# A change to a kernel

A Trainium2 kernel in raw Bass. Each change is traced through the code before it is run; then its result is given, and at the end why.

## The inputs

From the reference program:

~~~python
D_MODEL = 1024
BATCH = 1
SEQ = 512
DEPTH = 2
HEAD_DIM = 64
N_HEADS = D_MODEL // HEAD_DIM
N_MIXERS = 4
GROUP_HEADS = N_HEADS // N_MIXERS
GROUP_WIDTH = GROUP_HEADS * HEAD_DIM
D_FF = 4 * D_MODEL
NORM_EPS = 1e-6
Q_BLOCK = 128
NEG_INF = -1e30
FORCE = 1e30
TINY = 1e-30
N_BUCKETS = 32
MAX_DISTANCE = 128
N_BIAS_HEADS = 3 * GROUP_HEADS
MOBA_BLOCK = 256
MOBA_TOPK = 3
MOBA_Q_CHUNK = 64
NSA_KV_DIM = HEAD_DIM
CMP_LEN = 32
CMP_STRIDE = 16
CMP_HIDDEN = 256
SLC_LEN = 64
SLC_TOPN = 4
WINDOW = 512
DIFF_HALF = HEAD_DIM // 2
SPLIT_SIZES = ((GROUP_WIDTH,) * 3
               + (GROUP_WIDTH,) * 3
               + (GROUP_WIDTH,)
               + (NSA_KV_DIM,) * 6
               + (3 * GROUP_HEADS,)
               + (GROUP_WIDTH,) * 3)
D_IN = sum(SPLIT_SIZES)
D_FF_2 = 2816
D_POOL = 256
POOL_WINDOWS = (2, 4, 8, 16)
POOL_GROUP = D_POOL // len(POOL_WINDOWS)
D_CONV = 256
CONV_WIDTH = 3
NA_HEADS = 8
NA_HEAD_DIM = 64
D_NA = NA_HEADS * NA_HEAD_DIM
def setup_inputs(seed=0):
    out = dict(first_inputs(seed))
    for name, value in second_inputs(seed + 1).items():
        if name != "x":
            out[name + "_2"] = value
    return out
def setup_inputs(seed=0):
    import zlib
    import numpy as np
    out = dict(_drawn_inputs(seed))
    spreads = {}
    factors = {'cmp_pos_k': 23.094,
     'cmp_pos_v': 3.044,
     'diff_lambda': 15.2,
     'pool_scale_2': 3.249,
     'rpb_2': 64.0}
    for name, (base, spread) in spreads.items():
        noise = np.random.default_rng([zlib.crc32(name.encode()), seed]).standard_normal(out[name].shape)
        drawn = base * np.exp(spread * noise) if base else spread * noise
        out[name] = jnp.asarray(drawn.astype(out[name].dtype))
    for name, factor in factors.items():
        out[name] = (out[name] * factor).astype(out[name].dtype)
    return out
~~~

## The kernel

This version passes the check below. Parts that the changes do not touch are left out, as marked.

~~~python
import math
from collections import namedtuple
from contextlib import ExitStack
import numpy as np
import concourse.bass as bass
from concourse import mybir
ALU = mybir.AluOpType
ACT = mybir.ActivationFunctionType
AX = mybir.AxisListType
F32 = mybir.dt.float32
F32R = mybir.dt.float32r
P = 128
DEPTH = 2
SEQ = 512
D_MODEL = 1024
NT = SEQ // P
NC = D_MODEL // P
HEAD = 64
HEADS = 4
# ... lines 20 to 27 left out
N_BUCKETS, MAX_DISTANCE = 32, 128
CMP_LEN, CMP_STRIDE, CMP_HIDDEN = 32, 16, 256
# ... lines 30 to 33 left out
DIFF_HALF = HEAD // 2
# ... lines 35 to 44 left out
NA_TILES = ((0, 2), (0, 3), (1, 3), (2, 2))
# ... lines 46 to 48 left out
NA_BIAS = GRID_H * (NA_REACH + 2 * NA_EDGE)
# ... lines 50 to 54 left out
SLOTS = 4
BLOCKS_AT = 12 * SEQ
PIECE = NC * P
# ... lines 58 to 60 left out
ROUND_MLP = ROUND_OUT + R_OUT
R_PART1 = R_UP + R_DOWN
ROUNDS1 = ROUND_MLP + PARTS1 * R_PART1
# ... lines 64 to 142 left out
    at, out = 0, {}
# ... lines 144 to 147 left out
CONST, CONST_W = columns(ident=P, ones=P, neg_rows=12, head_ones=P, strict=SEQ, cover=N_SLC, past=NT * N_SLC,
# ... lines 149 to 152 left out
def emit(nc, x_in, weights, const_in, bucket_in, par1_in, par2_in, table_in, rpb_in, out):
    with ExitStack() as ctx:
        def sb(name, shape, dtype=F32):
            return ctx.enter_context(nc.sbuf_tensor(name, shape, dtype))
        def sem(name):
            return ctx.enter_context(nc.semaphore(name))
        bias_rows = nc.dram_tensor("bias_rows", (12, SEQ + P), F32, kind="Internal").ap()
        bias_scratch = nc.dram_tensor("bias_scratch", (12, P, SEQ + P), F32, kind="Internal").ap()
        xT = sb("xT", [P, NC, SEQ])
# ... lines 162 to 169 left out
        const = sb("const", [P, CONST_W])
# ... lines 171 to 177 left out
            blkH = blocks_ctx.enter_context(nc.sbuf_tensor("blkH", [P, CMP_LEN + 1, HEAD], F32R))
# ... lines 179 to 182 left out
        big = sb("big", [P, 32 * SEQ])
# ... lines 184 to 191 left out
        ident, ones = c("ident"), c("ones")
        space = big[:, :].rearrange("p (f s) -> p f s", s=SEQ)
# ... lines 194 to 214 left out
        pair_bias = cut(2 * NA_BIAS).rearrange("p (h k) -> p h k", h=2)
# ... lines 216 to 229 left out
        stage_bias = [pair_bias[:, :, 0:SEQ], mixT[:, 0:2, :], None, None,
                      side[:, 1:3, :], pair_bias[:, :, 0:SEQ], side[:, 1:3, :], pair_bias[:, :, 0:SEQ]]
        t5_nsa = mixT[:, 0:4, :]
        logits = [score, pair_bias[:, :, 0:SEQ]]
# ... lines 234 to 241 left out
        bucket = score[:, :, :].rearrange("p b s -> p (b s)")[0:N_BUCKETS + 1, 0:SEQ + P]
        vec = probT[:, :, :].rearrange("p b s -> p (b s)")[0:12, 0:SEQ + P]
        squares = space[:, 16:16 + NC, :]
        evac = space[:, 24:26, :]
        raw = space[:, 26:28, :]
        chunk_squares = space[:, 28:30, :]
        stat = rows[:, 1, :]
        square_sum, variance = space[:, 30, :], space[:, 31, :]
        last_square = space[:, 30, :]
# ... lines 251 to 263 left out
        cmax, csum = bit(NT * HEADS), bit(NT * HEADS)
# ... lines 265 to 268 left out
        h1v = sb("h1v", [P, 2, HEADS, CMP_PAD])
        vc_diag = sb("vc_diag", [P, GROUP])
        cmp_bias = sb("cmp_bias", [P, NT, HEADS, CMP_PAD])
        cmp_mask = sb("cmp_mask", [P, NT, HEADS, CMP_PAD])
        pc = sb("pc", [P, NT, HEADS, CMP_PAD])
        pcg = sb("pcg", [P, NT, HEADS, CMP_PAD])
# ... lines 275 to 277 left out
        tab33 = sb("tab33", [N_BUCKETS + 1, 12])
        def bank(name):
            return ctx.enter_context(nc.psum_tensor(name, [P, SEQ], F32))
        acc = [bank("acc0"), bank("acc1")]
        scp = [bank("score0"), bank("score1")]
        trp = [bank("trans0"), bank("trans1")]
        outp, spare = bank("outp"), bank("spare")
        w_loaded = [sem(f"w_loaded{s}") for s in range(SLOTS)]
# ... lines 286 to 292 stand in the diff
        last_squared = sem("last_squared")
        centre_summed, centre_ready, centre_out, first_centred = (
            sem("centre_summed"), sem("centre_ready"), sem("centre_out"), sem("first_centred"))
        squares_added, ln_total, mean_squared, var_ready = (
            sem("squares_added"), sem("ln_total"), sem("mean_squared"), sem("var_ready"))
        hid_ready, relu_ready = sem("hid_ready"), sem("relu_ready")
# ... lines 299 to 306 stand in the diff
        stat_ready, ln_stat_ready = sem("stat_ready"), sem("ln_stat_ready")
        ln_summed, ln_squared, ln_var, ln_rstd, ln_scaled = (
            sem("ln_summed"), sem("ln_squared"), sem("ln_var"), sem("ln_rstd"), sem("ln_scaled"))
        lam_dots, lam_exps = sem("lam_dots"), sem("lam_exps")
        v_ready = sem("v_ready")
# ... lines 312 to 332 left out
        def big_pad(n, wide):
            return big[:, n * wide:(n + 1) * wide]
        block = ctx.enter_context(nc.Block())
        def settle(eng, *waits):
            waits = [(s, eng.compute_val(value)) for s, value in waits]
            eng.wait_ge(const_loaded, 16)
            for s, value in waits:
                eng.wait_ge(s, value)
        def begin(eng, stage):
# ... lines 342 to 363 stand in the diff
            for n, r_gu in zip(PARTS2, R_GU):
                ffn += [(r_gu, PIECE), (R_DOWN, n * P)]
            runs = ffn + [(NA_PIECES // SLOTS + R_OUT, PIECE)] + ffn
            layer_size = sum(k * SLOTS * P * w for k, w in runs)
            with sp.Fori(0, DEPTH) as layer:
                at, rounds = DEPTH * ROUNDS1 * SLOTS * size, ROUND_B2
                for k, w in runs:
                    with sp.Fori(0, k) as r:
                        for s in range(SLOTS):
                            piece(layer * layer_size + r * (SLOTS * P * w) + (at + s * P * w), w, s,
# ... lines 374 to 376 left out
            for s in range(SLOTS):
                last = DEPTH * (ROUNDS1 * SLOTS * size + layer_size)
                piece(last + s * size, PIECE, s, (ROUND_B2 + DEPTH * ROUNDS2 - 1) * SLOTS + s + 1)
        @block.tensor
        def _(pe):
# ... lines 382 to 391 left out
            def group(j, rnd, gp, n=NC, hi=opH, lo=opL, ready=None):
                pe.wait_ge(evacuated[j % 2], gp + j // 2)
                product(j, rnd, acc[j % 2], n, hi, lo, ready)
# ... lines 395 to 401 left out
            def first_groups(n, rnd, gp, banks):
                for j in range(2):
                    pe.wait_ge(evacuated[j], gp)
                pe.wait_ge(split_done, rnd * SLOTS + len(banks))
                for k in range(NC):
                    pe.wait_ge(op_hi, n * NC + (k + 1))
                    w = slice(k * P, (k + 1) * P)
                    for j, bank in enumerate(banks):
                        pe.matmul(bank[:, :], wH[:, j, w], opH[:, k, :], start=k == 0, stop=False)
                        pe.matmul(bank[:, :], wL[:, j, w], opH[:, k, :], start=False, stop=False)
                for j, bank in enumerate(banks):
                    for k in range(NC):
                        pe.wait_ge(op_lo, n * NC + (k + 1))
                        mm = pe.matmul(bank[:, :], wH[:, j, k * P:(k + 1) * P], opL[:, k, :],
                                       start=False, stop=k == NC - 1)
                    mm.then_inc(pieces_done, 1)
            def centred_group(d, rounds, gp, n, hi, lo, m):
                rnd, slot, accum = rounds + d // SLOTS, d % SLOTS, acc[d % 2][:, :]
                pe.wait_ge(evacuated[d % 2], gp + d // 2)
                pe.wait_ge(split_done, rnd * SLOTS + (slot + 1))
                for k in range(n):
# ... lines 423 to 426 left out
                    if d == 2 and k == n - 4:
                        pe.wait_ge(evacuated[0], gp + 1)
                        pe.matmul(scp[0][:, :], ones, xT[:, 0, :], start=True, stop=True).then_inc(centre_summed, 1)
# ... lines 430 to 434 left out
            def keep_warm(rnd, count):
                pe.wait_ge(split_done, rnd * SLOTS + 1)
                for _ in range(count):
                    pe.matmul(spare[:, :], wH[:, 0, 0:P], wH[:, 0, 0:SEQ], start=True, stop=True)
            def norm(n, rnd):
                keep_warm(rnd, 12)
                settle(pe, (stat_ready, n))
                pe.matmul(scp[0][:, :], ones, stat, start=True, stop=True).then_inc(summed, 1)
                keep_warm(rnd, 13)
                finish(pe, pe_end)
            def layer_norm(m, rnd):
                keep_warm(rnd, 8)
                settle(pe, (ln_total, m * 2 + 1))
                pe.matmul(scp[0][:, :], ones, stat, start=True, stop=True).then_inc(ln_summed, 1)
                settle(pe, (ln_total, m * 2 + 2))
                pe.matmul(scp[1][:, :], ones, square_sum, start=True, stop=True).then_inc(ln_var, 1)
# ... lines 451 to 465 left out
            def attention(layer):
                at = layer * MAPS1
                done, gp = layer * (ROUNDS1 * SLOTS), layer * GPS1 + GP_SETUP
                def open_piece(name):
                    m = A_BANK[name]
                    pe.wait_ge(evacuated[m % 2], gp + m // 2)
                    pe.wait_ge(split_done, done + (A_AT[name] + 1))
                    return A_AT[name] % SLOTS, acc[m % 2][:, :]
                def piece(name):
                    slot, to = open_piece(name)
                    for k in range(NC):
                        mm = three(to, slot, slice(k * P, (k + 1) * P), k, k == 0, k == NC - 1)
                        if k == NC - 1:
                            mm.then_inc(pieces_done, 1)
                        if k in (2, 5, NC - 1):
                            yield
# ... lines 482 to 484 left out
                def landed(name):
                    m = A_BANK[name]
                    pe.wait_ge(evacuated[m % 2], gp + (m // 2 + 1))
# ... lines 488 to 570 left out
                def scores(u):
# ... lines 572 to 579 left out
                    for b in range(2):
# ... lines 581 to 584 left out
                        else:
                            q, k, _ = cores[x.stage - 2]
                            first = HEAD * x.part + DIFF_HALF * b if x.kind == "diff" else HEAD * b
# ... lines 588 to 630 left out
                def out_group(d, order, first_block, first_piece, m):
                    pe.wait_ge(evacuated[m % 2], gp + m // 2)
# ... lines 633 to 681 left out
            def na_piece(layer, n):
                pe.wait_ge(evacuated[n % 2], layer * GPS2 + (GP_B2 + GP_NA + n // 2))
# ... lines 684 to 699 left out
            def neighbourhood(layer):
# ... lines 701 to 704 left out
                def scores(u):
# ... lines 706 to 708 left out
                    if t == 0:
                        for name in (f"q{pair}", f"k{pair}"):
                            pe.wait_ge(evacuated[NA_AT[name] % 2], gp + (NA_AT[name] // 2 + 1))
# ... lines 712 to 726 left out
                def values(u):
# ... lines 728 to 735 left out
                    for j in range(n):
                        for hh in range(2):
                            mm = pe.matmul(outp[HEAD * hh:HEAD * (hh + 1), t * P:(t + 1) * P], v_head(hh, v)(k0 + j),
# ... lines 739 to 744 left out
                first_groups(layer * SPLITS2 + SPLIT_B2, layer * ROUNDS2 + (ROUND_B2 + ROUND_NA), gp, acc)
# ... lines 746 to 760 left out
                for i in range(2):
                    settle(pe, (pooled, layer * 2 + i + 1))
                    for g in range(2):
                        mm = pe.matmul(half_of(scp[i], g)[:, :], half_of(p2("pool_w"), g)[:, i * HEAD:(i + 1) * HEAD],
# ... lines 765 to 767 left out
            def ffn(split, rounds, gps, hids, m):
                for part, (r_gu, n) in enumerate(zip(R_GU, PARTS2)):
                    if part == 0:
                        first_groups(split, rounds, gps, acc + trp[0:1])
                        product(SLOTS - 1, rounds, trp[1])
                    with pe.Fori(1 if part == 0 else 0, r_gu) as r:
# ... lines 774 to 776 left out
                            if d < 2:
                                group(d, rounds + r_gu, gps + n, n, hidH, hidL,
                                      (lambda k: (hid_ready, hids + k + 1)) if d == 0 else None)
                            else:
                                centred_group(d, rounds + r_gu, gps + n, n, hidH, hidL, m)
# ... lines 782 to 806 stand in the diff
                attention(layer)
                rounds, gps = layer * ROUNDS1 + ROUND_MLP, layer * GPS1 + (GP_SETUP + GP_MLP)
                group(0, rounds, gps, NC, scaledH, scaledL, lambda k: (scaled_lo, layer * NC + (k + 1)))
                settle(pe, (stat_ready, layer * 2 + 1))
                pe.matmul(scp[0][:, :], ones, stat, start=True, stop=True).then_inc(summed, 1)
                for j in range(1, SLOTS):
                    group(j, rounds, gps, NC, scaledH, scaledL)
                with pe.Fori(1, R_UP) as r:
                    four(r + rounds, r * 2 + gps, NC, scaledH, scaledL)
                down(rounds + R_UP, gps + PART // 2, layer * (PARTS1 * PART), PART)
                with pe.Fori(1, PARTS1) as part:
                    rounds = layer * ROUNDS1 + part * R_PART1 + ROUND_MLP
                    gps = layer * GPS1 + part * GP_PART1 + (GP_SETUP + GP_MLP)
                    with pe.Fori(0, R_UP) as r:
                        four(r + rounds, r * 2 + gps, NC, scaledH, scaledL)
                    down(rounds + R_UP, gps + PART // 2, layer * (PARTS1 * PART) + part * PART, PART)
                norm(layer * 2 + 2, layer * ROUNDS1 + ROUNDS1)
            with pe.Fori(0, DEPTH) as layer:
# ... lines 825 to 830 left out
                first_groups(layer * SPLITS2 + (SPLIT_B2 + 1), rounds + ROUND_OUT2, gps + GP_OUT2, acc)
# ... lines 832 to 838 left out
            for n in range(2 * NT):
                t, half = n // 2, n % 2
                if n >= 2:
                    pe.wait_ge(out_copied, n - 1)
                for k in range(NC // 2):
                    mm = pe.transpose(acc[n % 2][:, k * P:(k + 1) * P],
                                      xT[:, half * NC // 2 + k, t * P:(t + 1) * P], ident)
                mm.then_inc(out_turned, 1)
        @block.scalar
        def _(act):
            def copy(to, src, scale=1.0):
                return act.activation(to, src, ACT.Copy, scale=scale)
# ... lines 851 to 854 left out
            def op_high(src, k, n=None):
                if n is not None:
                    act.wait_ge(op_raw, n * NC + k + 1)
                copy(opH[:, k, :], src[:, k, :]).then_inc(op_hi, 1)
            def norm(n):
                act.wait_ge(summed, n + 1)
                power(rows[:, 0, :], scp[0][:, :], 1.0 / D_MODEL, eps_norm, rstd_ready)
# ... lines 862 to 864 left out
            def centred_squares(m, gp):
                act.wait_ge(centre_summed, m + 1)
                copy(centre_row[:, :], scp[0][0:1, :], -1.0 / P).then_inc(centre_ready, 1)
                for k in range(NC):
                    if k < 2:
                        act.wait_ge(first_centred, m + 1)
                    else:
                        settle(act, (evacuated[k % 2], gp + (k // 2 + 1)), (squares_added, m * (NC - 1) + (k - 1)))
                    act.activation(chunk_squares[:, k % 2, :], xT[:, k, :], ACT.Square).then_inc(ln_squared, 1)
            def layer_norm(m, at, which):
                act.wait_ge(ln_summed, m + 1)
                act.activation(variance, scp[0][:, :], ACT.Square, scale=1.0 / D_MODEL).then_inc(mean_squared, 1)
# ... lines 877 to 879 left out
                for k in range(NC):
                    act.wait_ge(ln_scaled, m * NC + k + 1)
                    act.activation(opH[:, k, :], xT[:, k, :], ACT.Identity, bias=biases[k]).then_inc(op_hi, 1)
                for k in range(NC):
                    act.wait_ge(op_lo, at * NC + k + 1)
                    act.activation(xT[:, k, :], xT[:, k, :], ACT.Identity, bias=biases[k])
                finish(act, act_end)
            def load_t5(to, head, heads, loaded):
                act.dma_start(to, bass.AP(bias_scratch.tensor, head * (P * (SEQ + P)) + (P - 1),
                                          [[SEQ + P - 1, P], [P * (SEQ + P), heads], [1, SEQ]])
                              ).then_inc(loaded, 16)
            def load_stage_bias(stage):
                first = {0: HEADS, 4: 2 * HEADS, 6: 0}[stage // 2 * 2]
                load_t5(stage_bias[stage], first + stage % 2 * 2, 2, bias_loaded[stage])
            def attention(layer):
                at = layer * MAPS1
                done = layer * (ROUNDS1 * SLOTS)
                def high_for(n):
                    slot = n % SLOTS
                    settle(act, (w_loaded[slot], layer * (ROUNDS1 * 16) + (n // SLOTS * 16 + 32)),
                           (pieces_done, done + (n + 1)))
                    copy(wH[:, slot, :], wraw[:, slot, :]).then_inc(high_done, 1)
                def out_of(name):
# ... lines 903 to 916 left out
                    src = trp[m % 2] if name in "wg" else acc[m % 2]
                    copy(to, src[:, :], scale).then_inc(evacuated[m % 2], 1)
                    if name[0] == "v":
                        act.drain().then_inc(v_ready, 1)
                def values_by_key(core):
                    act.wait_ge(v_turned, layer * 6 + (core + 1))
                    copy(flat2(cores[core][2]), spare[:, :]).then_inc(v_copied, 1)
# ... lines 924 to 929 stand in the diff
                for i, to, src in ((1, vs_nat, trp[0]), (2, vw_nat, trp[1])):
                    act.wait_ge(ns_turned, layer * 3 + i)
                    copy(flat2(to), src[:, :])
                    copy(side[HEAD:P, i, :], side[0:HEAD, i, :]).then_inc(ns_keys, 1)
                act.wait_ge(ns_turned, layer * 3 + 3)
                act.activation(gates, outp[:, :].rearrange("p (t g) -> p t g", t=NT)[:, :, 0:12], ACT.Exp,
# ... lines 936 to 944 left out
                copy(rows[0:HEAD, 1, 0:CMP_HIDDEN], scp[0][0:HEAD, 0:CMP_HIDDEN]).then_inc(hid_out, 1)
# ... lines 946 to 949 left out
                for kv in range(2):
                    copy(gx[:, 2 * kv:2 * kv + 2, :],
                         scp[1][:, 0:2 * HEAD].rearrange("p (h k n) -> p h k n", h=2, k=2)[:, :, kv, :])
                act.drain()
                act.activation(gt[:, :, 0:N_CMP], gx[:, :, 0:N_CMP], ACT.Square).then_inc(hid_sq, 1)
# ... lines 955 to 960 left out
                for half in range(2):
                    rows_of = slice(HEAD * half, HEAD * (half + 1))
                    copy(kc_diag[rows_of, CMP_PAD * half:CMP_PAD * half + N_CMP], scp[0][rows_of, 0:N_CMP])
                for h in range(HEADS):
                    to = slice(h * CMP_PAD, (h + 1) * CMP_PAD)
                    copy(vc_diag[to, h * HEAD:(h + 1) * HEAD], scp[1][to, 0:HEAD])
# ... lines 967 to 977 left out
                copy(pcT, trp[1][:, :]).then_inc(pc_copied, 1)
                act.wait_ge(imp_ready, layer + 1)
                act.wait_ge(pc_turned, layer * 2 + 2)
                copy(pcT, trp[0][:, :]).then_inc(pc_copied, 1)
# ... lines 982 to 1009 left out
                def turned_out(u):
# ... lines 1011 to 1014 left out
                    for b in range(1 if x.kind == "diff" else 2):
                        act.wait_ge(transposed, at + (2 * u + 2 if x.kind == "diff" else 2 * u + b + 1))
                        copy(probT[:, b, 0:width], trp[b][:, 0:width]).then_inc(pt_ready, 2 if x.kind == "diff" else 1)
                def mix_high(n):
# ... lines 1019 to 1025 left out
                    copy(opH[:, k, :], mixT[:, k, :]).then_inc(mix_hi, 1)
                for i in range(N_STEPS):
# ... lines 1028 to 1046 left out
                    for pair in range(PAIRS):
                        if i == LAST[4 + pair] + 4:
                            act.wait_ge(stage_read, layer * STAGES_A + (5 + pair))
                            act.activation(rows[:, 0, :], mixT[:, 6 + pair, :], ACT.Square).then_inc(df_sq, 1)
# ... lines 1051 to 1075 left out
            def neighbourhood(layer):
                mb = layer * (2 * NA_UNITS) + DEPTH * MAPS1
                tb = layer * (2 * NA_UNITS) + DEPTH * TRS1
                def out_of(n):
# ... lines 1080 to 1087 left out
                    elif name[0] == "k":
                        copy(kk.rearrange("p (c r) -> p r c", r=GRID_H), by_row).then_inc(done, 1)
                    elif name[0] == "v":
                        copy(vT.rearrange("p (c r) -> p r c", r=GRID_H), by_row).then_inc(done, 1)
                        act.drain().then_inc(v_ready, 1)
                    else:
                        copy(side[:, int(name[1]), :], src).then_inc(done, 1)
                def values_by_key(pair):
                    act.wait_ge(v_turned, layer * NA_PAIRS + (DEPTH * 6 + pair + 1))
                    copy(flat2(na_qkv(pair)[2]), spare[:, :]).then_inc(v_copied, 1)
# ... lines 1098 to 1107 left out
                def turned_out(u):
                    width = NA_KEYS[u % NT]
                    for hh in range(2):
# ... lines 1111 to 1113 left out
                        copy(probT[:, hh, 0:width], trp[hh][:, 0:width]).then_inc(pt_ready, 1)
# ... lines 1115 to 1127 left out
                for i in range(2):
                    act.wait_ge(pool_mm, layer * 2 + i + 1)
                    act.activation(mixT[:, i, :], scp[i][:, :], ACT.Copy, scale=p2("pool_scale")[:, i:i + 1])
                finish(act, act_end)
            def ffn(stage, rounds, count, m, at, which):
                def gate(r, j, src):
                    settle(act, (pieces_done, r * SLOTS + rounds * SLOTS + 2 * j + 1),
                           *[(evacuated[1], r * 2 + count)][j:])
                    act.activation(evac[:, j, :], src[:, :], ACT.Silu).then_inc(evacuated[0], 1)
                    act.drain().then_inc(silu_ready, 1)
                act.preload_act_table(ACT.Silu)
                for part, (r_gu, n) in enumerate(zip(R_GU, PARTS2)):
                    if part == 0:
                        for j, src in enumerate((acc[0], trp[0])):
                            gate(0, j, src)
                    with act.Fori(1 if part == 0 else 0, r_gu) as r:
                        for j in range(2):
                            gate(r, j, acc[0])
# ... lines 1146 to 1151 left out
                              ).then_inc(par_loaded, 16)
            act.preload_act_table_set("natural_log_exp_and_others")
            act.dma_start(bucket, bucket_in).then_inc(table_loaded, 16)
            act.dma_start(tab33[0:N_BUCKETS, :], table_in).then_inc(table_loaded, 16)
# ... lines 1156 to 1181 stand in the diff
                begin(act, stage + ST_ATT)
                norm(layer * 2)
                norm_high(layer, mixT)
                attention(layer)
# ... lines 1186 to 1188 left out
                with act.Fori(0, PARTS1) as part:
                    gps = layer * GPS1 + part * GP_PART1 + (GP_SETUP + GP_MLP)
                    for j in range(PART):
                        settle(act, (evacuated[j % 2], gps + (j // 2 + 1)))
                        act.activation(hidH[:, j, :], evac[:, j % 2, :], ACT.Square).then_inc(relu_ready, 1)
                settle(act, (evacuated[1], layer * GPS1 + (GPS1 + GP_SETUP)))
                act.activation(last_square, xT[:, NC - 1, :], ACT.Square).then_inc(last_squared, 1)
# ... lines 1196 to 1198 left out
            norm_high(DEPTH, xT)
            finish(act, act_end)
            with act.Fori(0, DEPTH) as layer:
# ... lines 1202 to 1220 left out
            for n in range(2 * NT):
                act.wait_ge(out_turned, n + 1)
                copy(big[:, n * SEQ:(n + 1) * SEQ], acc[n % 2][:, :]).then_inc(out_copied, 1)
                if n % 2:
                    t = n // 2
                    act.wait_ge(out_copied, n + 1)
                    act.dma_start(out[t * P:(t + 1) * P, :], big[:, t * D_MODEL:(t + 1) * D_MODEL]
# ... lines 1228 to 1230 left out
        def _(dve):
            def split(rnd, slot):
                dve.wait_ge(w_loaded[slot], rnd * 16 + 32)
                dve.wait_ge(pieces_done, rnd * SLOTS + slot + 1)
                split_piece(slot)
            def split_piece(slot):
                dve.tensor_copy(wH[:, slot, :], wraw[:, slot, :])
                dve.drain()
                dve.tensor_tensor(wL[:, slot, :], wraw[:, slot, :], wH[:, slot, :].bitcast(F32), ALU.subtract
                                  ).then_inc(split_done, 1)
# ... lines 1241 to 1251 left out
            def add_centred(rounds, m, scale):
# ... lines 1253 to 1272 left out
                dve.tensor_tensor(stat, stat, xT[:, NC - 1, :], ALU.add).then_inc(ln_total, 1)
# ... lines 1274 to 1279 left out
            def layer_norm(m, which, at):
                gains = [p2("ln_g")[:, which * NC + k:which * NC + k + 1] for k in range(NC)]
                biases = [p2("ln_b")[:, which * NC + k:which * NC + k + 1] for k in range(NC)]
                def centre(k):
                    dve.scalar_tensor_tensor(xT[:, k, :], scp[0][:, :], -1.0 / D_MODEL, xT[:, k, :], ALU.mult, ALU.add)
                def scale(k):
                    dve.scalar_tensor_tensor(xT[:, k, :], xT[:, k, :], gains[k], rows[:, 0, :], ALU.mult, ALU.mult
# ... lines 1287 to 1290 left out
                dve.scalar_tensor_tensor(variance, scp[1][:, :], 1.0 / D_MODEL, variance, ALU.mult, ALU.subtract
# ... lines 1292 to 1301 left out
                for k in range(NC):
                    settle(dve, (op_hi, at * NC + k + 1))
                    dve.scalar_tensor_tensor(opL[:, k, :], xT[:, k, :], biases[k], opH[:, k, :].bitcast(F32),
# ... lines 1305 to 1307 left out
            def gates_of(branch):
                g = gates[:, :, branch * HEADS:(branch + 1) * HEADS]
                return g.unsqueeze(3).to_broadcast([P, NT, HEADS, N_CMP])
            def attention(layer):
# ... lines 1312 to 1316 left out
                    dve.tensor_tensor(wL[:, slot, :], wraw[:, slot, :], wH[:, slot, :].bitcast(F32), ALU.subtract
                                      ).then_inc(split_done, 1)
                def build_blocks():
                    settle(dve, (evacuated[0], gp + 1))
                    src = side[:, 0, :]
# ... lines 1322 to 1327 stand in the diff
                                for kv in range(2)]
                    for p, n in diagonal:
                        dve.tensor_copy(blkH[p, 0:CMP_LEN, n], blocks[p, :, 0:N_CMP])
                    dve.drain()
                    dve.wait_ge(low_cleared, layer + 1)
# ... lines 1333 to 1336 left out
                def compressed_bias():
                    settle(dve, (t5_loaded, layer * 16 + 16))
                    for t in range(NT):
                        n = (t + 1) * P // CMP_STRIDE - 1
                        first = (NT - 1 - t) * P + CMP_LEN - 1
                        dve.tensor_copy(cmp_bias[:, t, :, 0:n],
                                        t5_nsa[:, :, first:first + (n - 1) * CMP_STRIDE + 1:CMP_STRIDE])
# ... lines 1344 to 1370 left out
                for h in range(2):
                    dve.tensor_tensor(h1v[:, h, :, 0:N_CMP],
                                      gx[:, 2 + h, 0:N_CMP].unsqueeze(1).to_broadcast([P, HEADS, N_CMP]),
                                      gt[:, 2 + h, 0:N_CMP].unsqueeze(1).to_broadcast([P, HEADS, N_CMP]), ALU.mult)
# ... lines 1375 to 1380 left out
                def spread(a):
                    return a.unsqueeze(2).to_broadcast([P, NT * HEADS, N_CMP])
# ... lines 1383 to 1428 left out
                def add_bias(u):
                    x = UNITS[u]
                    width = tiles_of(x)
                    for b in range(2):
                        m = (2 * u + b) % STATS
                        waits = [(scores_ready, at + (2 * u + b + 1))]
                        if x.kind == "stick":
# ... lines 1436 to 1439 left out
                            settle(dve, *waits)
# ... lines 1441 to 1454 left out
                        settle(dve, *waits)
                        dve.tensor_tensor_reduce(ring[:, 2 * SLOT_OF[u] + b, 0:width], scp[b][:, 0:width], bias, -1.0, 3e38,
                                                 ALU.add, ALU.min, negmax[:, m:m + 1]).then_inc(biased, 1)
                def weigh(u):
# ... lines 1459 to 1480 left out
                    if x.kind == "nsa":
                        first = (1 + x.part) * HEADS + x.pair * 2
# ... lines 1483 to 1525 left out
                def add_group(group):
# ... lines 1527 to 1529 left out
                    else:
                        dve.wait_ge(pieces_done, layer * (ROUNDS1 * SLOTS) + R_ATT * SLOTS + (NC if group >= NC else OUT_A))
                    dve.tensor_tensor(xT[:, d, :], acc[m % 2][:, :], xT[:, d, :], ALU.add).then_inc(evacuated[m % 2], 1)
# ... lines 1533 to 1584 left out
            def neighbourhood(layer):
# ... lines 1586 to 1590 left out
                def landed(name):
                    n = NA_AT[name]
                    dve.wait_ge(evacuated[n % 2], gp + (n // 2 + 1))
                def add_bias(u):
# ... lines 1595 to 1598 left out
                    for hh in range(2):
# ... lines 1600 to 1605 left out
                        settle(dve, *waits)
# ... lines 1607 to 1660 left out
            def add_tile(rounds, r, j, scale):
                dve.wait_ge(pieces_done, r * SLOTS + rounds * SLOTS + j + 1)
                tile = r * SLOTS + j
                x = xT[:, tile, :] if isinstance(tile, int) else xT[:, bass.ds(tile, 1), :].rearrange("p a s -> p (a s)")
                if scale is None:
                    ins = dve.tensor_tensor(x, acc[j % 2][:, :], x, ALU.add)
                else:
                    ins = dve.scalar_tensor_tensor(x, x, scale, acc[j % 2][:, :], ALU.mult, ALU.add)
                ins.then_inc(evacuated[j % 2], 1)
            def add_out(rounds, scale=None):
                with dve.Fori(0, R_OUT) as r:
# ... lines 1672 to 1681 left out
            def ffn(stage, rounds, silu, m, which, at, par_at=None):
                def hidden(r, j, src):
# ... lines 1684 to 1686 left out
                    dve.scalar_tensor_tensor(raw[:, j, :], src[:, :], 0.5, evac[:, j, :], ALU.mult,
                                             ALU.mult).then_inc(evacuated[1], 1)
# ... lines 1689 to 1694 left out
                for part, (r_gu, n) in enumerate(zip(R_GU, PARTS2)):
                    if part == 0:
                        for j, src in enumerate((acc[1], trp[1])):
                            hidden(0, j, src)
                    with dve.Fori(1 if part == 0 else 0, r_gu) as r:
                        for j in range(2):
                            hidden(r, j, acc[1])
# ... lines 1702 to 1713 left out
            dve.memset(one_col, 1.0)
            dve.memset(vc_diag[:, :], 0.0)
            dve.memset(kc_diag, 0.0)
            dve.memset(h1v[:, :, :, :], 0.0)
# ... lines 1718 to 1731 stand in the diff
                dve.wait_ge(par_loaded, layer * 16 + 16)
                norm(layer * 2, p1("norm_attn"), mixT, layer * SPLITS1)
                attention(layer)
                begin(dve, stage + ST_MLP)
                with dve.Fori(0, PARTS1) as part:
                    rounds = layer * ROUNDS1 + part * R_PART1 + ROUND_MLP
                    tiles = layer * (PARTS1 * PART) + part * PART
                    for j in range(PART):
# ... lines 1740 to 1742 left out
                        settle(dve, *waits)
                        dve.scalar_tensor_tensor(evac[:, j % 2, :], acc[j % 2][:, :], 0.0, rows[:, 0, :],
                                                 ALU.max, ALU.mult).then_inc(evacuated[j % 2], 1)
# ... lines 1746 to 1754 left out
            norm(2 * DEPTH, p1("final_norm"), xT, DEPTH * SPLITS1)
            finish(dve, dve_end)
            with dve.Fori(0, DEPTH) as layer:
# ... lines 1758 to 1772 left out
        def _(pool):
            def add_squares(layer, gp):
                for k in range(NC - 1):
                    settle(pool, (evacuated[k % 2], gp + (k // 2 + 1)))
                    pool.drain()
                    to = stat if k == 0 else chunk_squares[:, k % 2, :]
                    pool.tensor_tensor(to, xT[:, k, :], xT[:, k, :], ALU.mult)
# ... lines 1780 to 1782 left out
                settle(pool, (last_squared, layer + 1))
# ... lines 1784 to 1824 left out
            with pool.Fori(0, DEPTH) as layer:
# ... lines 1826 to 1831 left out
                for u, x in enumerate(UNITS):
# ... lines 1833 to 1835 left out
                    for hh in range(2):
# ... lines 1837 to 1841 left out
                        settle(pool, *waits)
# ... lines 1843 to 1894 left out
def _constants():
# ... lines 1896 to 1919 left out
    for name, tile in (("first", 0), ("inner", 1), ("last", NT - 1)):
        left = np.clip(tile * NA_COLS + qc - NA_COLS // 2, 0, GRID_W - NA_COLS)
        first, n = NA_TILES[tile]
# ... lines 1923 to 1929 left out
def _pieces(inputs):
# ... lines 1931 to 1936 left out
    at = np.concatenate([[0], np.cumsum(sizes)]).tolist()
    for l in range(DEPTH):
# ... lines 1939 to 1946 left out
        for name in A_ORDER:
# ... lines 1948 to 1956 left out
            else:
                first = (0, 14, 3)[n // 2]
# ... lines 1959 to 2016 left out
        at = (RPB_PAD - 1 + (np.arange(NA_HEADS) * RPB_H * RPB_W)[None, :, None, None]
              + ((GRID_H - 1 - row)[:, None, None, None] + np.arange(GRID_H)[None, None, :, None]) * RPB_W
              - col[:, None, None, None] + np.arange(NA_REACH)[None, None, None, :])
# ... lines 2020 to 2023 left out
def kernel(**inputs):
# ... lines 2025 to 2028 left out
    const, bucket = _constants()
# ... lines 2030 to 2048 left out
~~~

## The check

Each version is built for the chip and then run in the instruction-level simulator with its race detector on. The run must end, and the outputs must be finite and agree with the reference within bounds. A version can fail by a data race, a semaphore race, a deadlock, NaN or inf, wrong values, a read of memory that it has not written, or a refusal by the build. The simulator fills memory that was never written with NaN and refuses most reads of bytes that still belong to an earlier tile. The race detector takes semaphore waits and drains, with what follows from them, as order. Queue order serves between TensorE's matmuls and transposes, except in the row-tile case below; on another engine it does not order a compute instruction's write after an earlier compute instruction's read, whatever the distance. It also counts as data races, when nothing orders them, two engines on one PSUM bank and 32-partition quadrant, reads included; two matmuls from different row tiles of one tiling mode into one bank and quadrant; and two Pool instructions in which different Q7 cores both read or both write the same 16 partitions, the cores being counted from each operand's start partition. A wait on an engine's compute instruction covers its earlier compute instructions. Most reads of SBUF or PSUM bytes last written under another tensor's name are refused, padding included.

## Change 1, to the kernel above

~~~diff
--- before.py
+++ after.py
@@ -286,7 +286,8 @@
         pieces_done = sem("pieces_done")
         evacuated = [sem("evacuated0"), sem("evacuated1")]
         const_rest = sem("const_rest")
-        const_loaded, x_loaded, table_loaded = sem("const_loaded"), sem("x_loaded"), sem("table_loaded")
+        const_loaded, table_loaded = sem("const_loaded"), sem("table_loaded")
+        x_loaded = [sem(f"x_loaded{t}") for t in range(NT)]
         par_loaded, rpb_loaded = sem("par_loaded"), sem("rpb_loaded")
         split_done, high_done = sem("split_done"), sem("high_done")
         op_raw, op_hi, op_lo = sem("op_raw"), sem("op_hi"), sem("op_lo")
@@ -299,8 +300,8 @@
         bias_stored = sem("bias_stored")
         rows_stored, t5_loaded, stored = sem("rows_stored"), sem("t5_loaded"), sem("stored")
         pe_end, act_end, dve_end, pool_end = sem("pe_end"), sem("act_end"), sem("dve_end"), sem("pool_end")
-        x_turned, vec_ready, vec_copied, tab_set, zeroed = (sem("x_turned"), sem("vec_ready"), sem("vec_copied"),
-                                                            sem("tab_set"), sem("zeroed"))
+        x_turned, vec_ready, vec_copied, tab_set = (sem("x_turned"), sem("vec_ready"), sem("vec_copied"),
+                                                            sem("tab_set"))
         scaled_hi, scaled_lo, out_done = sem("scaled_hi"), sem("scaled_lo"), sem("out_done")
         squared, summed, rstd_ready = sem("squared"), sem("summed"), sem("rstd_ready")
         chunk_squared, square_added = sem("chunk_squared"), sem("square_added")
@@ -342,22 +343,36 @@
             settle(eng, *[(end, stage) for end in (pe_end, act_end, dve_end, pool_end)])
         def finish(eng, end):
             eng.drain().then_inc(end, 1)
+        def x_bank(t, half):
+            return (acc, trp)[t % 2][half]
+        def x_part(a, t, half):
+            return a[:, half * SLOTS:(half + 1) * SLOTS, t * P:(t + 1) * P]
+        def by_chunk(bank):
+            return bank[:, :].rearrange("p (k s) -> p k s", k=SLOTS)
         @block.sync
         def _(sp):
             first = CONST["neg_rows"][1]
             sp.dma_start(const[:, 0:first], const_in[:, 0:first]).then_inc(const_loaded, 16)
-            sp.dma_start(space[:, 0:2 * NT, :].rearrange("p (t h) s -> p t (h s)", t=NT),
-                         x_in.rearrange("(t p) d -> p t d", p=P)).then_inc(x_loaded, 16)
             def piece(offset, width, slot, split):
                 if split is not None:
                     sp.wait_ge(split_done, split)
                 sp.dma_start(wraw[:, slot, 0:width], bass.AP(weights.tensor, offset, [[width, P], [1, width]])
                              ).then_inc(w_loaded[slot], 16)
             size = P * PIECE
+            for t in range(NT):
+                if t < SLOTS - 1:
+                    piece(t * size, PIECE, t, None)
+                sp.dma_start(big[:, t * D_MODEL:(t + 1) * D_MODEL], x_in[t * P:(t + 1) * P, :]).then_inc(x_loaded[t], 16)
+            piece((SLOTS - 1) * size, PIECE, SLOTS - 1, None)
+            sp.dma_start(const[:, first:], const_in[:, first:]).then_inc(const_rest, 16)
             for s in range(SLOTS):
-                piece(s * size, PIECE, s, None)
-            sp.dma_start(const[:, first:], const_in[:, first:]).then_inc(const_rest, 16)
-            with sp.Fori(1, DEPTH * ROUNDS1) as r:
+                piece((SLOTS + s) * size, PIECE, s, s + 1)
+            sp.wait_ge(rows_stored, 16)
+            for head in (HEADS, 0, 2 * HEADS):
+                sp.dma_start(bias_scratch[head:head + HEADS],
+                             bias_rows[head:head + HEADS].unsqueeze(1).to_broadcast([HEADS, P, SEQ + P])
+                             ).then_inc(bias_stored, 16)
+            with sp.Fori(2, DEPTH * ROUNDS1) as r:
                 for s in range(SLOTS):
                     piece(r * (SLOTS * size) + s * size, PIECE, s, r * SLOTS + s - SLOTS + 1)
             ffn = []
@@ -782,25 +797,39 @@
                     else:
                         down(rounds + r_gu, gps + n, hids, n)
                     rounds, gps, hids = rounds + r_gu + R_DOWN, gps + n + NC // 2, hids + n
+            def turn_x(t):
+                pe.wait_ge(x_loaded[t], 16)
+                for k in range(NC):
+                    half = k // SLOTS
+                    if t >= 2 and k % SLOTS == 0:
+                        pe.wait_ge(evacuated[half], t - 1)
+                    at = t * D_MODEL + k * P
+                    mm = pe.transpose(x_bank(t, half)[:, k % SLOTS * P:(k % SLOTS + 1) * P], big[:, at:at + P], ident)
+                    if k % SLOTS == SLOTS - 1:
+                        mm.then_inc(x_turned, 1)
+            def sum_x(t):
+                pe.wait_ge(squared, 2 * t + 2)
+                for k in range(NC):
+                    mm = pe.matmul(scp[0][:, t * P:(t + 1) * P], ones, squares[:, k, t * P:(t + 1) * P],
+                                   start=k == 0, stop=k == NC - 1)
+                return mm
             pe.wait_ge(const_loaded, 16)
-            pe.wait_ge(x_loaded, 16)
-            for k in range(NC):
-                if k >= 2:
-                    pe.wait_ge(evacuated[k % 2], k // 2)
-                for t in range(NT):
-                    at = t * D_MODEL + k * P
-                    mm = pe.transpose(acc[k % 2][:, t * P:(t + 1) * P], big[:, at:at + P], ident)
-                mm.then_inc(x_turned, 1)
+            turn_x(0)
             pe.wait_ge(table_loaded, 32)
-            pe.matmul(scp[0][0:12, 0:SEQ], tab33[:, :], bucket[:, 0:SEQ], start=True, stop=True)
-            pe.matmul(scp[1][0:12, 0:P], tab33[:, :], bucket[:, SEQ:SEQ + P], start=True, stop=True
+            pe.wait_ge(tab_set, 1)
+            pe.matmul(spare[0:12, 0:SEQ], tab33[:, :], bucket[:, 0:SEQ], start=True, stop=True)
+            pe.matmul(outp[0:12, 0:P], tab33[:, :], bucket[:, SEQ:SEQ + P], start=True, stop=True
                       ).then_inc(vec_ready, 1)
+            turn_x(1)
+            sum_x(0)
+            turn_x(2)
+            sum_x(1)
+            turn_x(3)
             pe.wait_ge(vec_copied, 1)
             finish(pe, pe_end)
-            for k in range(NC):
-                pe.wait_ge(squared, k + 1)
-                mm = pe.matmul(scp[0][:, :], ones, squares[:, k, :], start=k == 0, stop=k == NC - 1)
-            mm.then_inc(summed, 1)
+            sum_x(2)
+            sum_x(3).then_inc(summed, 1)
+            keep_warm(0, 8)
             finish(pe, pe_end)
             with pe.Fori(0, DEPTH) as layer:
                 stage = layer * STAGES1 + 1
@@ -924,6 +953,7 @@
                 for name in ("c", "s", "w", "g", "p0", "p1"):
                     out_of(name)
                     high_for(A_AT[name])
+                act.wait_ge(const_rest, 16)
                 act.wait_ge(bias_stored, 48)
                 load_t5(t5_nsa, HEADS, HEADS, t5_loaded)
                 load_stage_bias(0)
@@ -1156,26 +1186,20 @@
             load_par1(0)
             act.wait_ge(const_loaded, 16)
             copy(ones_row[:, :], ones[0:1, :])
-            act.wait_ge(zeroed, 1)
             copy(tab33[N_BUCKETS:N_BUCKETS + 1, :], c("neg_rows")[N_BUCKETS:N_BUCKETS + 1, :]).then_inc(tab_set, 1)
-            for k in range(0, NC, 2):
-                act.wait_ge(x_turned, k + 1)
-                copy(xT[:, k, :], acc[0][:, :]).then_inc(evacuated[0], 1)
-            act.wait_ge(vec_ready, 1)
-            copy(vec[:, 0:SEQ], scp[0][0:12, 0:SEQ])
-            copy(vec[:, SEQ:SEQ + P], scp[1][0:12, 0:P])
-            act.drain().then_inc(vec_copied, 1)
-            act.wait_ge(vec_copied, 1)
-            act.dma_start(bias_rows[:, :], vec).then_inc(rows_stored, 16)
-            for k in range(NC):
-                act.wait_ge(evacuated[k % 2], k // 2 + 1)
-                act.activation(squares[:, k, :], xT[:, k, :], ACT.Square).then_inc(squared, 1)
-            act.wait_ge(rows_stored, 16)
-            for head in (HEADS, 0, 2 * HEADS):
-                act.dma_start(bias_scratch[head:head + HEADS],
-                              bias_rows[head:head + HEADS].unsqueeze(1).to_broadcast([HEADS, P, SEQ + P])
-                              ).then_inc(bias_stored, 16)
-            act.wait_ge(const_rest, 16)
+            for t in range(NT):
+                act.wait_ge(x_turned, 2 * t + 1)
+                act.activation(x_part(squares, t, 0), by_chunk(x_bank(t, 0)), ACT.Square).then_inc(squared, 1)
+                copy(x_part(xT, t, 0), by_chunk(x_bank(t, 0))).then_inc(evacuated[0], 1)
+                settle(act, (evacuated[1], t + 1))
+                act.activation(x_part(squares, t, 1), x_part(xT, t, 1), ACT.Square).then_inc(squared, 1)
+                if t == 1:
+                    act.wait_ge(vec_ready, 1)
+                    copy(vec[:, 0:SEQ], spare[0:12, 0:SEQ])
+                    copy(vec[:, SEQ:SEQ + P], outp[0:12, 0:P])
+                    act.drain().then_inc(vec_copied, 1)
+                    act.wait_ge(vec_copied, 1)
+                    act.dma_start(bias_rows[:, :], vec).then_inc(rows_stored, 16)
             finish(act, act_end)
             with act.Fori(0, DEPTH) as layer:
                 stage = layer * STAGES1 + 1
@@ -1322,6 +1346,7 @@
                     dve.tensor_tensor(blocks[:, :, 0:N_CMP],
                                       bass.AP(src.tensor, src.offset, [list(src.ap[0]), [1, CMP_LEN], [CMP_STRIDE, N_CMP]]),
                                       p1("pos").unsqueeze(2).to_broadcast([P, CMP_LEN, N_CMP]), ALU.add)
+                    dve.wait_ge(rows_stored, 16)
                     dve.memset(blkH[:, :, :].bitcast(F32), 0.0)
                     dve.drain()
                     diagonal = [(slice(HEAD * kv, HEAD * (kv + 1)), slice(CMP_PAD * kv, CMP_PAD * kv + N_CMP))
@@ -1718,14 +1743,16 @@
             dve.memset(pc[:, :, :, :], 0.0)
             dve.memset(pcg[:, :, :, :], 0.0)
             dve.memset(cmp_bias[:, :, :, :], NEG)
-            dve.memset(pair_bias, 0.0).then_inc(zeroed, 1)
-            for k in range(1, NC, 2):
-                dve.wait_ge(x_turned, k + 1)
-                dve.tensor_copy(xT[:, k, :], acc[1][:, :]).then_inc(evacuated[1], 1)
-            for s in range(SLOTS):
-                dve.wait_ge(w_loaded[s], 16)
-                split_piece(s)
+            dve.memset(pair_bias, 0.0)
+            for t in range(NT):
+                if t < SLOTS - 1:
+                    dve.wait_ge(w_loaded[t], 16)
+                    split_piece(t)
+                dve.wait_ge(x_turned, 2 * t + 2)
+                dve.tensor_copy(x_part(xT, t, 1), by_chunk(x_bank(t, 1))).then_inc(evacuated[1], 1)
             finish(dve, dve_end)
+            dve.wait_ge(w_loaded[SLOTS - 1], 16)
+            split_piece(SLOTS - 1)
             with dve.Fori(0, DEPTH) as layer:
                 stage = layer * STAGES1 + 1
                 begin(dve, stage + ST_ATT)
~~~

### Trace

1. The hunks in order.
- `x_loaded` becomes four semaphores; `zeroed` goes.
- Helpers `x_bank`, `x_part` and `by_chunk` are added.
- The sync queue interleaves pieces 0 to 2 with four x loads, then issues piece 3, the rest of `const`, round 1 of the pieces and the three `bias_scratch` stores. Its loop starts at 2.
- PE: `turn_x` uses acc and trp, `sum_x` uses `scp[0]`, the vec matmuls move to `spare` and `outp`, and `keep_warm(0, 8)` is added.
- Act: `const_rest` is awaited inside `attention`; the setup loop runs over t.
- DVE: a `rows_stored` wait precedes the `blkH` memset; the setup loop is interleaved with splits; slot 3 is split after `finish`.

2. Do the sync waits keep their numbers? Round 1 waits `s + 1` on `split_done`: 1, 2, 3, 4. The old loop at r=1 gave 4+s-4+1, the same. At r=2, s=0 it waits 5. DVE splits slots 0, 1, 2 in its loop and slot 3 after `finish`, so 4 is reached. `w_loaded[slot]` is 16 until the split of that slot is done, since the second load waits for it; `dve.wait_ge(w_loaded[t], 16)` can be met by one load only. `split_piece` increments on the `wL` instruction, which follows the drain and reads `wraw` last, so reloading `wraw` is ordered.

3. Transposes. t=0 uses acc, t=1 trp, t=2 acc, t=3 trp. At t=2 PE waits `evacuated[half]` >= 1 and at t=3 >= 2. For half 0 act issues the Square of the bank, then the copy, which carries the increment; a wait on it covers the earlier Square. For half 1 only DVE reads the bank; act squares half 1 from `xT` after `settle(act, (evacuated[1], t + 1))`. Act and DVE therefore read different banks.
   `x_turned` goes 1, 2, ..., 8; act waits 1, 3, 5, 7 and DVE 2, 4, 6, 8. Each bank is complete when its count arrives. Each `evacuated` ends at 4, as the old loop over NC=8 chunks left it, so `GP_SETUP` still fits.

4. Shapes. `x_part` is [128, 4, 128] with row step 512, and `by_chunk` makes [128, 4, 128] from a 512-column bank. Act and DVE read fp32 PSUM and write SBUF, which is legal. Transposed chunk k = half*4+j lands in `xT[:, k, t*P:]`, matching PE's `k % SLOTS * P`.

5. `sum_x` opens four accumulation groups in one bank. The Trainium skill's PSUM page says a first matmul clears the bits of the whole bank but not its data, and that groups open at once are the danger. Here group t ends at k=7 before group t+1 starts, and no later matmul adds into older columns. The sums stand. `squared` rises by two per t, and `sum_x(t)` waits 2t+2. `summed` is incremented once, by the last matmul.

6. Deadlock? PE runs turn 0, vec, turn 1, sum 0 (squared 2), turn 2 (evacuated 1), sum 1 (squared 4), turn 3 (evacuated 2), `vec_copied`. Act at t=1 does both squares before `vec_ready`, which PE gave before turn 1. DVE needs only `w_loaded[0..2]`, whose loads wait for nothing. Sync waits `split_done` 4, then `rows_stored`, which act issues at t=1; DVE's slot 3 needs only its load, issued earlier. No cycle appears.

7. The table row. PE no longer reaches the vec matmul through evacuations that follow act's tab33 copy. `pe.wait_ge(tab_set, 1)` now orders that copy, and `table_loaded` 32 covers both DMAs.
   `spare` is next written by `keep_warm`, after `vec_copied`; act's reads of `spare` and `outp` precede the drain that increments it. `keep_warm(0, 8)` waits `split_done` 1, and slot 0 of `wH` is rewritten only after `pieces_done` 1, a product later on PE.

8. Removed `zeroed`. Which act writes lose their order after DVE's memsets? From the first `evacuated[1]` wait at t=0 on, act is again after all of them, so vec is covered. Before it stand the tab33 row, `squares[:, 0:4, 0:128]` and `xT` half 0. The open question is whether `pair_bias` or `kc_diag` shares bytes with slots 16 to 19 of `big`. The definition of `cut` is left out, so the overlap cannot be shown.

9. Does vec lie under `squares`? In the old code squares were written while the `bias_rows` DMA could still read vec, because `rows_stored` was awaited only afterwards. That would have been a race, so vec is disjoint.
   For `bucket` (in `score`) the old squares followed `vec_ready`; the new first squares do not follow the matmul that reads bucket. The placement of `score` is left out too. This remains a possible race that no printed line establishes.

10. `rows_stored` is no longer behind act's `finish`, so writers over vec need their own order. Act's `turned_out` into `probT` comes after `bias_stored` 48, whose DMAs sync issued after `rows_stored`. DVE's `blkH` memset has the new wait. Pool's clearing behind `low_cleared` is unseen; its address relative to vec is not printed.
    The three stores on `bias_stored` are awaited only at the full 48, so partial completions cannot deceive the wait.

11. `const_rest` also leaves the setup barrier. Act waits for it before `load_t5`, so DVE's `compressed_bias` (through `t5_loaded`) and everything after the bias loads follows. `build_blocks` reads `side` and `p1("pos")`, neither of them in `const`. `ident`, `ones` and `neg_rows` are served by `const_loaded`, as the setup's tab33 copy already required. An early reader of the later columns is not printed.

12. DVE's `finish` before slot 3's split: consumers of slot 3 use `split_done`, not `dve_end`. PE keeps two `finish` calls, act and DVE one each in setup, so stage counts hold.

13. Weighing. Every printed count, bank and semaphore closes. The riskiest new access is act's early first Square into `squares`, reading a bank that PE refills; the refill is closed by `pe.wait_ge(evacuated[half], t - 1)`. What is left is aliasing in `big` for `score`, `pair_bias` and `kc_diag`, Pool's clearing relative to vec, and hidden readers of the late constants; any of these would be a data race. The added `tab_set`, `rows_stored` and `const_rest` waits replace the orders seen to be lost. The forecast is a pass, with a data race as the main alternative.

Verdict before the run: it passes the check (chance of passing: 66 in 100).

### Result

The version passed the check.

## Why change 1 passed

A near version failed with a data race:

~~~text
RaceCondition: Single-core race (core 0)
WRITE(blkH) without proper synchronization with prior op READ(big) that updates rows_stored to 16, but this WRITE only waited on rows_stored >= 0. The prior op is SDMA packets on HWDGE queue of Activation (qActDynamicHW) engines 0,1,2,3,4,5,6,7,8,9,10,11 (#3 on engine 0).
Prior Instruction I-8302 : ACT DMACopy wait:S[vec_copied]>=1 out=[dt.float32@bias_rows_set:[[640, 12], [1, 640]]] in=[dt.float32@big_set+6144:[[16384, 12], [1, 640]]] queue=qActDynamicHW mode=Copy oob_is_err=True cce_op=AluOpType.bypass single_packet=False ant_dge_precooked=True  update:S[rows_stored]+=16
[cut]
~~~

From that version to this one:

~~~diff
--- before.py
+++ after.py
@@ -1347,4 +1347,5 @@
                                       bass.AP(src.tensor, src.offset, [list(src.ap[0]), [1, CMP_LEN], [CMP_STRIDE, N_CMP]]),
                                       p1("pos").unsqueeze(2).to_broadcast([P, CMP_LEN, N_CMP]), ALU.add)
+                    dve.wait_ge(rows_stored, 16)
                     dve.memset(blkH[:, :, :].bitcast(F32), 0.0)
                     dve.drain()
~~~

The weakest place is `vec`. In the old kernel Act waited for `rows_stored` 16 before its setup `finish`, so every engine passing `begin` came after the DMA that reads `vec`. The change moves that wait to the sync queue, and Act's `finish` no longer covers the DMA.

DVE's `build_blocks` then starts on `settle(dve, (evacuated[0], gp + 1))`. Act gives that count in its first copies, before `act.wait_ge(bias_stored, 48)`, so nothing there carries the order.

The near version lacks only `dve.wait_ge(rows_stored, 16)`. Its message names a write of `blkH` (DVE's, by the line that mends it) against Act's DMA I-8302, which reads `big_set+6144` for 12 rows of 640, "only waited on rows_stored >= 0". 6144 is also `BLOCKS_AT = 12 * SEQ`, and a row is 16384 = 32 * SEQ elements; that `blkH` sits on those bytes follows from the message, its placement line being left out.

The deciding rule, from the check's text and the message, is that a DMA's read must be ordered before the overwrite. The Trainium skill's DMA page says likewise that only the full completion count shows a transfer has finished. A chip run of either version is not run.

The trace in hindsight. The forecast was right. Step 10 decided it: it saw `rows_stored` leave Act's `finish` and named the new wait before the `blkH` memset.

Step 6 is false in "DVE needs only `w_loaded[0..2]`": the loop also waits `x_turned` 2, 4, 6, 8, which PE gives, still without a cycle.

Steps 8, 9 and 10 left doubts on unprinted placements (`pair_bias`, `score`, Pool's clearing), and step 11 on readers of late constants; the pass settles them for the simulator. Step 9's inference that `vec` is disjoint from `squares` agrees with the message: columns 6144 to 6783 against 8192 onward. Step 13 ranked the first Square as riskiest, though the near run shows the `blkH` write was the exposed one.

To carry over. When a wait on a DMA's completion moves from an engine's setup barrier to another queue, list every later writer of the DMA's source bytes, under any name, and check that each still waits for that completion.
